# A change to a kernel

A Trainium2 kernel in Tile. Each change is traced through the code before it is run; then its result is given, and at the end why.

## The inputs

From the reference program:

~~~python
D_MODEL = 1024
BATCH = 1
SEQ = 2048
DEPTH = 1
GRID_W = 64
ROPE_THETA = 10000.0
Q_BLOCK = 128
EPS = 1e-6
MLA_HEADS = 8
Q_LORA = 384
KV_LORA = 256
MLA_NOPE = 64
MLA_ROPE = 32
MLA_V = 64
MLA_QK = MLA_NOPE + MLA_ROPE
GQA_HEADS = 8
GQA_KV_HEADS = 2
GQA_HD = 64
IN_SPLITS = (Q_LORA, KV_LORA, MLA_ROPE, GQA_HEADS * GQA_HD, GQA_KV_HEADS * GQA_HD, GQA_KV_HEADS * GQA_HD)
IN_WIDTH = sum(IN_SPLITS)
MLA_OUT = MLA_HEADS * MLA_V
GQA_OUT = GQA_HEADS * GQA_HD
MIX_WIDTH = MLA_OUT + GQA_OUT
D_FF = int(math.ceil((8 * D_MODEL / 3) / 256) * 256)
kernel_name = "hybrid_mla_gqa_axial_encoder_block"
_drawn_inputs = setup_inputs
def setup_inputs(seed: int = 0) -> dict:
    key = jax.random.key(seed)
    ks = jax.random.split(key, 20)
    L = DEPTH
    def w(k, shape, fan_in):
        return jax.random.normal(k, shape, jnp.float32) * (fan_in ** -0.5)
    def gain(k, n):
        return 1.0 + 0.02 * jax.random.normal(k, (L, n), jnp.float32)
    return {
        "x": jax.random.normal(ks[0], (BATCH, SEQ, D_MODEL), jnp.float32),
        "norm1_g": gain(ks[1], D_MODEL),
        "w_in": w(ks[2], (L, D_MODEL, IN_WIDTH), D_MODEL),
        "q_a_norm_g": gain(ks[3], Q_LORA),
        "w_q_b": w(ks[4], (L, Q_LORA, MLA_HEADS * MLA_QK), Q_LORA),
        "kv_a_norm_g": gain(ks[5], KV_LORA),
        "w_kv_b": w(ks[6], (L, KV_LORA, MLA_HEADS * (MLA_NOPE + MLA_V)), KV_LORA),
        "mla_q_norm_g": gain(ks[7], MLA_QK),
        "mla_k_norm_g": gain(ks[8], MLA_QK),
        "gqa_q_norm_g": gain(ks[9], GQA_HD),
        "gqa_k_norm_g": gain(ks[10], GQA_HD),
        "mla_out_norm_g": gain(ks[11], MLA_OUT),
        "gqa_out_norm_g": gain(ks[12], GQA_OUT),
        "w_o": w(ks[13], (L, MIX_WIDTH, D_MODEL), MIX_WIDTH),
        "norm2_g": gain(ks[14], D_MODEL),
        "w_gate": w(ks[15], (L, D_MODEL, D_FF), D_MODEL),
        "w_up": w(ks[16], (L, D_MODEL, D_FF), D_MODEL),
        "w_down": w(ks[17], (L, D_FF, D_MODEL), D_FF),
    }
def setup_inputs(seed=0):
    import zlib
    import numpy as np
    out = dict(_drawn_inputs(seed))
    spreads = {}
    factors = {'q_a_norm_g': 5.767,
     'kv_a_norm_g': 2.945,
     'mla_q_norm_g': 5.577,
     'mla_k_norm_g': 4.836,
     'gqa_q_norm_g': 4.744,
     'gqa_k_norm_g': 4.756,
     'mla_out_norm_g': 5.149,
     'gqa_out_norm_g': 5.424,
     'norm2_g': 5.124}
    for name, (base, spread) in spreads.items():
        noise = np.random.default_rng([zlib.crc32(name.encode()), seed]).standard_normal(out[name].shape)
        drawn = base * np.exp(spread * noise) if base else spread * noise
        out[name] = __import__('jax').numpy.asarray(drawn.astype(out[name].dtype))
    for name, factor in factors.items():
        out[name] = (out[name] * factor).astype(out[name].dtype)
    return out
~~~

## The kernel

This version passes the check below. Parts that the changes do not touch are left out, as marked.

~~~python
import math
from contextlib import ExitStack
import numpy as np
import concourse.bass as bass
import concourse.tile as tile
from concourse import mybir
from concourse.masks import make_identity
from concourse._compat import with_exitstack
F32 = mybir.dt.float32
F32R = mybir.dt.float32r
BF16 = mybir.dt.bfloat16
AF = mybir.ActivationFunctionType
ALU = mybir.AluOpType
AX = mybir.AxisListType
PSUM = bass.MemoryType.PSUM
DRAM = bass.MemoryType.DRAM
P = 128
S = 2048
NT = S // P
D = 1024
KD = D // P
QL, KVL, ROPE, NOPE, QK, VD = 384, 256, 32, 64, 96, 64
H = 8
HD = 64
GKV = 2
FF = 2816
NF = FF // P
NP = NF // 2
EPS = 1e-6
GRID_W = 64
TAB = 2 * HD + 2 * ROPE
VW = 130
CH = 512
LK = H * QK
NCH = S // CH
def _bc(ap, axis, shape):
    return ap.unsqueeze(axis).to_broadcast(shape)
@with_exitstack
def hybrid_block_kernel(
# ... lines 40 to 45 left out
):
# ... lines 47 to 51 left out
    dram = ctx.enter_context(tc.tile_pool(name="dram", bufs=1, space=DRAM))
    const = ctx.enter_context(tc.tile_pool(name="const", bufs=1))
    d_qh = dram.tile([H, QK, S], F32, name="d_qh")
    d_ql = dram.tile([H, QK, S], F32, name="d_ql")
    d_kh = dram.tile([H, QK, S], F32, name="d_kh")
    d_kl = dram.tile([H, QK, S], F32, name="d_kl")
    d_gqh = dram.tile([H, HD, S], F32, name="d_gqh")
    d_gql = dram.tile([H, HD, S], F32, name="d_gql")
    d_gkh = dram.tile([GKV, HD, S], F32, name="d_gkh")
    d_gkl = dram.tile([GKV, HD, S], F32, name="d_gkl")
    d_v = dram.tile([H + GKV, P, NT, VW], F32, name="d_v")
    d_t = dram.tile([2, P, 2 * LK], F32, name="d_t")
    d_one = dram.tile([1, S], F32, name="d_one")
    d_x1 = dram.tile([NT, P, D], F32, name="d_x1")
    d_h = dram.tile([NCH, P, KD, CH], F32, name="d_h")
    d_s = dram.tile([2, 7, P, KD // 2, CH], F32, name="d_s")
    d_a = dram.tile([2, 7, NP, P, CH], F32, name="d_a")
    d_w = dram.tile([7, NP, P, CH], F32, name="d_w")
    ident = const.tile([P, P], F32, name="ident")
    make_identity(nc, ident)
    ones = const.tile([P, 1], F32, name="ones")
# ... lines 73 to 75 left out
    BANKS = {"sc": 4, "mx": 2, "px": 1, "py": 1}
    TURN = ["sc", "mx", "px", "sc", "sc", "mx", "sc", "py"]
    turn = [0]
    def pst(tag=None):
        uid[0] += 1
        if "a" in pools:
            return pools["a"].tile([P, CH], F32, tag="pa", name=f"pa_{uid[0]}")
        if tag is None:
            tag = TURN[turn[0] % len(TURN)]
            turn[0] += 1
        return pools["b"].tile([P, CH], F32, tag=tag, name=f"{tag}_{uid[0]}", bufs=BANKS[tag])
    def store(dst, src):
        nc.sync.dma_start(dst, src.bitcast(F32))
    def fetch(dst, src):
        nc.sync.dma_start(dst.bitcast(F32), src)
    NG = 23
    C_QA, C_KVA, C_MO, C_GO, C_N2, C_Q, C_K, C_IN = 0, 3, 5, 9, 13, 21, 22, 23
    gcol = const.tile([P, NG + KD], F32, name="gcol")
    grq = const.tile([P, ROPE], F32, name="grq")
    grk = const.tile([P, ROPE], F32, name="grk")
    ggq = const.tile([P, HD], F32, name="ggq")
    ggk = const.tile([P, HD], F32, name="ggk")
    nc.scalar.dma_start(ggq, gqa_q_norm_g[0].partition_broadcast(P))
    nc.scalar.dma_start(ggk, gqa_k_norm_g[0].partition_broadcast(P))
    def load_gains():
        for g, c, n in ((q_a_norm_g, C_QA, 3), (kv_a_norm_g, C_KVA, 2), (mla_out_norm_g, C_MO, 4),
                        (gqa_out_norm_g, C_GO, 4), (norm2_g, C_N2, 8)):
            nc.sync.dma_start(grow[c:c + n, :], g.rearrange("o (k p) -> (o k) p", p=P))
        nc.sync.dma_start(grow[C_Q:C_Q + 1, 0:NOPE], mla_q_norm_g[:, 0:NOPE])
        nc.sync.dma_start(grow[C_K:C_K + 1, 0:NOPE], mla_k_norm_g[:, 0:NOPE])
        nc.sync.dma_start(grq, mla_q_norm_g[0, NOPE:QK].partition_broadcast(P))
        nc.sync.dma_start(grk, mla_k_norm_g[0, NOPE:QK].partition_broadcast(P))
    small = ctx.enter_context(tc.tile_pool(name="small", bufs=4))
    def rstd_of(dst, v):
        uid[0] += 1
        t = small.tile([P, 16], F32, tag="rt", name=f"rt_{uid[0]}")[:, 0:dst.shape[-1]]
        nc.scalar.activation(out=t, in_=v, func=AF.Sqrt)
        nc.vector.reciprocal(dst, t)
        nc.vector.tensor_tensor(out=v, in0=v, in1=dst, op=ALU.mult)
        nc.vector.scalar_tensor_tensor(out=t, in0=v, scalar=-0.5, in1=dst, op0=ALU.mult, op1=ALU.mult)
        nc.vector.scalar_tensor_tensor(out=dst, in0=t, scalar=1.5, in1=dst, op0=ALU.add, op1=ALU.mult)
    def rstd(dst, src, mul, add, op=ALU.mult):
        uid[0] += 1
        v = small.tile([P, 16], F32, tag="rv", name=f"rv_{uid[0]}")[:, 0:dst.shape[-1]]
        nc.vector.tensor_scalar(out=v, in0=src, scalar1=mul, scalar2=add, op0=op, op1=ALU.add)
        rstd_of(dst, v)
    def split_w(hi, lo, raw, col):
        nc.scalar.activation(out=hi, in_=raw, func=AF.Copy, scale=gcol[:, col:col + 1])
        nc.vector.scalar_tensor_tensor(out=lo, in0=raw, scalar=gcol[:, col:col + 1], in1=hi,
                                       op0=ALU.mult, op1=ALU.subtract)
    def mm3(dst, ah, al, bh, bl, first, last):
        nc.tensor.matmul(dst, ah, bh, start=first, stop=False)
        nc.tensor.matmul(dst, ah, bl, start=False, stop=False)
        nc.tensor.matmul(dst, al, bh, start=False, stop=last)
    def transpose_split(hi, lo, src, n):
        for b0 in range(0, n, 4):
            m = min(4, n - b0)
            tp = pst()
            for j in range(m):
                nc.tensor.transpose(tp[:, j * P:(j + 1) * P], src[:, (b0 + j) * P:(b0 + j + 1) * P], ident)
            hv = hi[:, b0:b0 + m, :].rearrange("p a b -> p (a b)")
            lv = lo[:, b0:b0 + m, :].rearrange("p a b -> p (a b)")
            nc.scalar.copy(hv, tp[:, 0:m * P])
            nc.vector.tensor_tensor(out=lv, in0=tp[:, 0:m * P], in1=hv, op=ALU.subtract)
    a_in, a_rest, a_ps = ExitStack(), ExitStack(), ExitStack()
    awg = a_in.enter_context(tc.tile_pool(name="awg", bufs=1))
    grow1 = awg.tile([KD, P], F32, name="grow1")
    grow = awg.tile([NG, P], F32, name="grow")
    nc.scalar.dma_start(grow1, norm1_g.rearrange("o (k p) -> (o k) p", p=P))
    nc.vector.memset(grow, 1.0)
    awm = a_rest.enter_context(tc.tile_pool(name="awm", bufs=1, side="right"))
    aw = a_rest.enter_context(tc.tile_pool(name="aw", bufs=1, side="right"))
    a1 = a_rest.enter_context(tc.tile_pool(name="a1", bufs=1, side="right"))
    a2 = a_rest.enter_context(tc.tile_pool(name="a2", bufs=2, side="right"))
    pools["a"] = a_ps.enter_context(tc.tile_pool(name="pa", bufs=8, space=PSUM))
    def gain_cols(src, c, n):
        gps = pst()
        nc.tensor.transpose(gps[:, 0:n], src, ident[:n, :n])
        nc.vector.tensor_copy(gcol[:, c:c + n], gps[:, 0:n])
    WIN, WGQ = 1440, 672
    wgh, wgl = ([awg.tile([P, WIN - WGQ], F32R, name=f"wg{e}{k}") for k in range(KD)] for e in "hl")
    wmh, wml = ([awm.tile([P, WGQ], F32R, name=f"wm{e}{k}") for k in range(KD)] for e in "hl")
    wqh = [aw.tile([P, H * QK], F32R, name=f"wqh{k}") for k in range(3)]
    wql = [aw.tile([P, H * QK], F32R, name=f"wql{k}") for k in range(3)]
    wkh = [aw.tile([P, H * P], F32R, name=f"wkh{k}") for k in range(2)]
    wkl = [aw.tile([P, H * P], F32R, name=f"wkl{k}") for k in range(2)]
    STB = 4
    slots = [("stg", a2, 2)] * 2 + [("st", a1, STB)] * STB
    slot = [0]
    def load_w(w, k, c0, hi, lo, col):
        tag, pool, bufs = slots[slot[0] % len(slots)]
        slot[0] += 1
        n = hi.shape[-1]
        raw = pool.tile([P, n], F32, tag=tag, name=f"raw_{col}_{k}_{c0}", bufs=bufs)
        nc.sync.dma_start(raw, w[k * P:(k + 1) * P, c0:c0 + n])
        split_w(hi, lo, raw, col)
    st = {}
    LAST = NT - 1
    def a_load(t):
        d = st[t] = {}
        d["x"] = xt = a2.tile([P, D], F32, tag="x", name=f"x_{t}")
        nc.sync.dma_start(xt, x[t * P:(t + 1) * P, :])
    def a_tab(t):
        d = st[t]
        d["tab"] = tab = a2.tile([P, TAB], F32, tag="tab", name=f"tab_{t}", bufs=3)
        nc.sync.dma_start(tab, rope_tab[t * P:(t + 1) * P, :])
    def a_t1(t, part):
        d = st[t]
        if part == 0:
            d["ss"] = ss = a2.tile([P, 5], F32, tag="ss", name=f"ss_{t}", bufs=3)
            for e, c in ((0, 0), (1, 4)):
                junk = a1.tile([P, CH], F32, tag="junk", name=f"jx{e}_{t}")
                nc.scalar.activation(out=junk, in_=d["x"][:, e * CH:(e + 1) * CH], func=AF.Square, scale=D ** -0.5,
                                     accum_out=ss[:, c:c + 1])
            d["xh"] = a1.tile([P, KD, P], F32R, tag="xh", name=f"xh_{t}", bufs=2)
            d["xl"] = a1.tile([P, KD, P], F32R, tag="xl", name=f"xl_{t}", bufs=2)
        ks = slice(4 * part, 4 * part + 4)
        transpose_split(d["xh"][:, ks], d["xl"][:, ks], d["x"][:, 4 * part * P:(4 * part + 4) * P], 4)
    P_GQA = (("pg", 672, 512), ("pv", 1184, 256))
    P_MLA = (("pc", 0, 384), ("pk", 384, 288))
    def a_p(ts, chunks):
        for t in ts:
            for nm, c0, n in chunks:
                st[t][nm] = pst()
        todo = [(k, t, c) for t in ts for c in chunks for k in range(KD)]
        if len(ts) > 1:
            todo.sort(key=lambda e: e[0])
        for k, t, (nm, c0, n) in todo:
            d = st[t]
            wh, wl, o = (wgh, wgl, c0 - WGQ) if c0 >= WGQ else (wmh, wml, c0)
            mm3(d[nm][:, 0:n], d["xh"][:, k, :], d["xl"][:, k, :],
                wh[k][:, o:o + n], wl[k][:, o:o + n], k == 0, k == KD - 1)
            if k < KD - 1 or nm not in ("pc", "pk"):
                continue
            ss, pt = d["ss"], d[nm]
            junk = a1.tile([P, CH], F32, tag="junk", name=f"j{nm}_{t}")
            if nm == "pc":
                d["craw"] = craw = a2.tile([P, 672], F32, tag="craw", name=f"craw_{t}")
                nc.scalar.copy(craw[:, 0:384], pt[:, 0:384])
                sums = ((0, QL, QL, 1),)
            else:
                nc.scalar.copy(d["craw"][:, 384:672], pt[:, 0:288])
                sums = ((0, KVL, KVL, 2), (KVL, 288, QK, 3))
            for b0, b1, m, c in sums:
                nc.scalar.activation(out=junk[:, b0:b1], in_=pt[:, b0:b1], func=AF.Square, scale=m ** -0.5,
                                     accum_out=ss[:, c:c + 1])
    def a_scal1(t):
        d = st[t]
        d["r"] = r = a2.tile([P, 8], F32, tag="r", name=f"r_{t}", bufs=3)
# ... lines 225 to 227 left out
        for nm, g in (("tq", ggq), ("tk", ggk)):
            d[nm] = tg = a2.tile([P, 2 * HD], F32, tag=nm, name=f"{nm}_{t}")
# ... lines 230 to 235 left out
    def a_scal2(t):
        d = st[t]
        ss, r = d["ss"], d["r"]
        rstd(r[:, 5:7], ss[:, 1:3], r[:, 1:2], EPS)
        nc.vector.tensor_scalar(out=r[:, 4:5], in0=ss[:, 3:4], scalar1=r[:, 1:2], scalar2=EPS,
                                op0=ALU.mult, op1=ALU.add)
        nc.vector.tensor_scalar(out=r[:, 5:7], in0=r[:, 5:7], scalar1=r[:, 0:1], scalar2=None,
                                op0=ALU.mult)
        d["r2"] = r2 = a2.tile([P, 2], F32, tag="r2", name=f"r2_{t}", bufs=3)
        nc.vector.tensor_tensor(out=r2, in0=r[:, 5:7], in1=r[:, 5:7], op=ALU.mult)
    def rope(src, cc, sn, nh, dim, nm, scratch=None):
        if scratch is None:
            scratch = a1.tile([P, H, HD], F32, tag="t2", name=f"t2_{nm}")[:, 0:nh, 0:dim]
# ... lines 249 to 258 left out
    def head_sums(dst, src, nh, dim, nm, n):
        junk = a1.tile([P, CH], F32, tag="junk", name=f"jh_{nm}")
        jv = junk[:, 0:nh * dim].rearrange("p (h d) -> p h d", d=dim)
        nc.scalar.activation(out=jv, in_=src, func=AF.Square, scale=n ** -0.5)
        nc.vector.tensor_reduce(out=dst, in_=jv, axis=AX.X, op=ALU.add)
    def scaled(dst, src, r, hs, nh, dim):
        nc.vector.scalar_tensor_tensor(out=dst, in0=src, scalar=r, in1=_bc(hs, 2, [P, nh, dim]),
                                       op0=ALU.mult, op1=ALU.mult)
    def a_gqa(t):
        d = st[t]
        r = d["r"]
        d["gqo"] = gqo = a1.tile([P, H, HD], F32, tag="gqo", name=f"gqo_{t}", bufs=2)
        d["gko"] = gko = a1.tile([P, GKV, HD], F32, tag="gko", name=f"gko_{t}", bufs=2)
        hs = a2.tile([P, H + GKV], F32, tag="hs", name=f"hs_{t}")
# ... lines 273 to 281 left out
    def a_gv(t):
        d = st[t]
        r = d["r"]
        d["vst"] = vst = a2.tile([P, H + GKV, VW], F32R, tag="stg", name=f"vst_{t}")
        nc.gpsimd.memset(vst[:, :, P:VW].bitcast(F32), 1.0)
        gv = d["pv"][:, P:2 * P].rearrange("p (h d) -> p h d", d=VD)
        nc.scalar.activation(out=vst[:, H:, VD:P], in_=gv, func=AF.Copy, scale=r[:, 0:1])
        nc.vector.scalar_tensor_tensor(out=vst[:, H:, 0:VD], in0=gv, scalar=r[:, 0:1],
                                       in1=vst[:, H:, VD:P], op0=ALU.mult, op1=ALU.subtract)
    def a_t3(t):
        d = st[t]
        if t < LAST:
            d["ch"] = a1.tile([P, 5, P], F32R, tag="ch", name=f"ch_{t}")
            d["cl"] = a1.tile([P, 5, P], F32R, tag="cl", name=f"cl_{t}")
        else:
            d["ch"] = a1.tile([P, KD, P], F32R, tag="xh", name=f"ch_{t}", bufs=2)
            d["cl"] = a1.tile([P, KD, P], F32R, tag="xl", name=f"cl_{t}", bufs=2)
        transpose_split(d["ch"], d["cl"], d["craw"], 5)
    def keep(t, c, src):
        nc.sync.dma_start(d_t[t - LAST + 1, :, c:c + LK], src.rearrange("p h d -> p (h d)"))
    def a_q1(t, banks=(None, None), mid=()):
        d = st[t]
        tab, r = d["tab"], d["r"]
        d["qo"] = a1.tile([P, H, QK], F32, tag="qo", name=f"qo_{t}")
        d["hq"] = hs = a2.tile([P, 2 * H], F32, tag="hq", name=f"hq_{t}")
        d["kp"] = kp = a2.tile([P, 1, ROPE], F32, tag="kp", name=f"kp_{t}")
# ... lines 308 to 336 left out
    def a_q(t):
        a_q1(t)
        hs = st[t]["hq"][:, 0:H]
        rstd(hs, hs, st[t]["r2"][:, 0:1], EPS)
        a_q2(t)
    def a_kv1(t, banks=(None, None)):
        d = st[t]
        d["ko"] = a1.tile([P, H, QK], F32, tag="ko", name=f"ko_{t}")
# ... lines 345 to 381 left out
    def a_kv(t, banks=(None, None)):
        a_kv1(t, banks)
        a_v(t)
        hs = st[t]["hq"][:, H:2 * H]
        rstd(hs, hs, st[t]["r2"][:, 1:2], st[t]["r"][:, 4:5])
        a_kv2(t)
    def a_qkv(t, mid):
# ... lines 389 to 392 left out
        v = small.tile([P, 16], F32, tag="rv", name=f"rvqk_{t}")
# ... lines 394 to 402 left out
    def behind(u):
        with tc.issue_after(rows0[0].ins):
            keep_v(kept.pop(0))
    def keep_v(t):
        store(d_v[0:H, :, t, :].rearrange("h p c -> p h c"), st[t]["vst"][:, 0:H])
    late = []
    T4 = {"q": ("qo", C_Q, d_qh, d_ql), "k": ("ko", C_K, d_kh, d_kl)}
    def t4_mm(t, nm, b0, bank=None):
        tp = pst(bank)
        for j in range(4):
            nc.tensor.transpose(tp[0:QK, j * P:(j + 1) * P], st[t][T4[nm][0]][:, b0 + j, :], ident)
        return tp
    def t4_parts(tp, nm, b0, hi, lo, which):
        g = gcol[0:QK, T4[nm][1]:T4[nm][1] + 1]
        hv = hi[:, b0:b0 + 4, :].rearrange("p a b -> p (a b)")
        lv = lo[:, b0:b0 + 4, :].rearrange("p a b -> p (a b)")
        if which == "h":
            nc.scalar.activation(out=hv, in_=tp[0:QK, :], func=AF.Copy, scale=g)
        else:
            nc.vector.scalar_tensor_tensor(out=lv, in0=tp[0:QK, :], scalar=g, in1=hv,
                                           op0=ALU.mult, op1=ALU.subtract)
    def t4_store(t, nm, hi, lo):
        tok = slice(t * P, (t + 1) * P)
        _, _, dh, dl = T4[nm]
        store(dh[:, :, tok].rearrange("h p s -> p h s"), hi)
        store(dl[:, :, tok].rearrange("h p s -> p h s"), lo)
    def a_t4m(t, which="qk"):
        for nm in which:
            hi = a1.tile([QK, H, P], F32R, tag="st", name=f"{nm}sh_{t}", bufs=STB)
            lo = a1.tile([QK, H, P], F32R, tag="st", name=f"{nm}sl_{t}", bufs=STB)
            for b0 in range(0, H, 4):
                tp = t4_mm(t, nm, b0)
                for which in "hl":
                    t4_parts(tp, nm, b0, hi, lo, which)
            t4_store(t, nm, hi, lo)
    def a_t4g(t):
        d = st[t]
        tok = slice(t * P, (t + 1) * P)
        hi = a1.tile([P, 5, P], F32R, tag="gst0", name=f"gsh_{t}")
        lo = a1.tile([P, 5, P], F32R, tag="gst1", name=f"gsl_{t}")
# ... lines 443 to 462 left out
    def a_next(t):
        if t < NT:
            a_load(t)
            a_tab(t)
    def load_in(ks, cut):
        c0, hi, lo = cut
        for k in ks:
            load_w(w_in, k, c0, hi[k], lo[k], C_IN + k)
    CUT_GQA, CUT_MLA = (WGQ, wgh, wgl), (0, wmh, wml)
    a_load(0)
    for part in range(2):
        a_t1(0, part)
    gain_cols(grow1, C_IN, KD)
    load_in((0,), CUT_GQA)
    a_load(1)
    load_in((1,), CUT_GQA)
    for part in range(2):
        a_t1(1, part)
    load_in(range(2, KD), CUT_GQA)
    for t in range(2):
        a_tab(t)
# ... lines 484 to 486 left out
    a_load(2)
    load_in(range(2, KD), CUT_MLA)
    load_gains()
    one = a1.tile([1, CH], F32, tag="junk", name="one")
# ... lines 491 to 557 left out
    op = c_stack.enter_context(tc.tile_pool(name="op", reuse_waits="tile", bufs=2))
    bs = b_stack.enter_context(tc.tile_pool(name="bs", reuse_waits="tile", bufs=2))
    UN = NT // 2
    QHB, QLB = 3, 2
    EXB, PHB, PLB = 3, 5, 6
    AHEAD = 24
    EARLY = 16
    LATE = 29.4
    HEADAT = 12
    GQA = dict(
        S=-1.6, E=-0.05, C=0.6, B=1.2, Cq=0.85, Bp=1.9, A=1.4, M=1.7, R=0.65, Sh=1.6, Sc=1.9, px=5.45,
        py=7.45, X=0.6, Y=0.75, Z=0.7, T=0.1, H=2.5, L=3.5,
        dx=[0.3, -0.3, -0.5, -0.5, -0.3, 0.0, -0.3, -0.6, -0.6, -0.35, -0.35, -0.35, -0.35, 0.1, 0.0, -0.4],
        dy=[0.6, 0.55, 0.35, 0.35, 0.35, 0.35, 0.35, 0.35, 0.35, 0.35, 0.1, 0.1, 0.1, 0.1, 0.1, 0.1],
        sums=[6, 7])
    MLA = dict(
        S=-1.75, E=-0.05, C=0.7, B=1.4, Cq=0.8, Bp=1.4, A=1.35, M=-4.1, R=0.5, Sh=1.6, Sc=1.2, px=5.9,
        py=7.35, X=1.0, Y=1.1, Z=0.75, T=0.1, H=4.2, L=4.6,
        dx=[0.0, -0.5, -0.5, -0.5, -1.0, 0.5, -0.2, -0.65, -0.85, -1.15, -1.15, -1.15, -1.15, -1.15, -0.65, -1.15],
        dy=[0.1, -0.15, -0.15, -0.15, -0.15, -0.15, -0.15, -0.35, -0.4, -0.4, -0.65, -0.45, -0.65, 0.05, -0.65, -0.65],
        sums=[])
    ORDER = list(range(H, 2 * H)) + list(range(H))
    CHUNKS = len(ORDER) * NCH
    TOTAL = CHUNKS * NT
    WOAT = ((TOTAL - 60, 8), (TOTAL - 40, 8), (TOTAL - 20, 20.9), (TOTAL - 18, 18.95))
    heads, shared, late_v = {}, {}, []
    def load_head(n):
# ... lines 585 to 587 left out
        if h < H:
            hd["kh"] = kh = op.tile([QK + 1, S], F32R, tag="op0", name=f"kh_{h}")
            hd["kl"] = kl = op.tile([QK, S], F32R, tag="op1", name=f"kl_{h}")
# ... lines 591 to 593 left out
        else:
# ... lines 595 to 599 left out
            else:
                hd["kk"] = kk = op.tile([P, S], F32R, tag="op0", name=f"kk_{h}")
                hd["k1"] = k1 = op.tile([HD + 1, S], F32R, tag="op1", name=f"k1_{h}")
# ... lines 603 to 613 left out
        if one is not None:
            fetch(one, d_one)
            hd["v"] = v = op.tile([P, NT, VW], F32R, tag="opv", name=f"v_{h}")
# ... lines 617 to 625 left out
    def load_q(u, lo):
        n, c = divmod(u, NCH)
        def get(dst, src):
            eng = nc.gpsimd if (u, lo) in ((QLB - 1, 1), (QHB - 1, 0)) else nc.sync
            eng.dma_start(dst.bitcast(F32), src)
        h = ORDER[n]
        cs = slice(c * CH, (c + 1) * CH)
        if lo:
            ql = bs.tile([QK, CH], F32R, tag="ql", name=f"ql_{u}", bufs=QLB)
            qs[u, 1] = ql
            if h < H:
                get(ql, d_ql[h, :, cs])
            else:
                get(ql[0:HD, :], d_gql[h - H, :, cs])
        else:
            qh = bs.tile([P, CH], F32R, tag="qh", name=f"qh_{u}", bufs=QHB)
            qs[u, 0] = qh
            if h < H:
                get(qh[0:QK, :], d_qh[h, :, cs])
            else:
                get(qh[0:HD, :], d_gqh[h - H, :, cs])
                get(qh[HD:P, :], d_gqh[h - H, :, cs])
    cms, pms, pcs, scs, exs, phs, pls = {}, {}, {}, {}, {}, {}, {}
    accs, pxs, pys, o65s, pts = {}, {}, {}, {}, {}
    def mla(u):
        return heads_mla[u // NCH]
    heads_mla = [h < H for h in ORDER]
    def pace(u):
        return MLA if mla(u) else GQA
    def row_sum(i):
        return i % UN in (pace(i // UN)["sums"] if i >= UN else (1, 3, 5, 7))
    def tail_sum(i):
        return row_sum(i) or i >= TOTAL // 2 - 3
    def block(m):
        u, r = divmod(m, NT)
        return (u, r % 4, r // 4) if u == 0 else (u, r // 4, r % 4)
    def max_mm(m):
        u, qt, kc = block(m)
        hd = heads[u // NCH]
        if m % NT == 0:
            cms[u] = (bs.tile([P, 4, 4], F32, tag="cm", name=f"cm_{u}"),
                      bs.tile([P, 4], F32, tag="cx", name=f"cx_{u}"))
# ... lines 668 to 675 left out
    def max_reduce(m):
        u, qt, kc = block(m)
        cm, cx = cms[u]
        nc.vector.tensor_reduce(out=cm[:, qt, kc:kc + 1], in_=pms.pop(m), axis=AX.X, op=ALU.max)
        if m % NT == NT - 1:
            nc.vector.tensor_reduce(out=cx, in_=cm, axis=AX.X, op=ALU.max)
    def shift_mm(u):
        pcs[u] = pc = pst("mx" if u else "sc")
        nc.tensor.transpose(pc[0:4, 0:P], cms.pop(u)[1], ident)
    def shift_row(u):
        cr = bs.tile([4, P], F32R, tag="cr", name=f"cr_{u}")
        nc.scalar.activation(out=cr, in_=pcs.pop(u)[0:4, 0:P], func=AF.Copy, scale=-1.0)
        dst = qs[u, 0][QK:QK + 1, :] if mla(u) else qs[u, 1][HD:HD + 1, :]
        row = nc.scalar.dma_start(dst.bitcast(F32).rearrange("o (a b) -> o a b", a=4), cr.bitcast(F32))
        if u == 0:
            rows0.append(row)
# ... lines 692 to 705 left out
    def expo(g):
        i, e = divmod(g, 2)
        out = scs[g]
        if row_sum(i):
            if e == 0:
                exs[i] = bw.tile([P, 2, CH], F32, tag="ex", name=f"ex_{i}", bufs=EXB)
            out = exs[i][:, e]
        nc.scalar.activation(out=out, in_=scs.pop(g) if row_sum(i) else out, func=AF.Exp,
                             scale=(QK if mla(g // NT) else HD) ** -0.5)
    def part(tiles, tag, i, bufs):
        if i not in tiles:
            tiles[i] = bw.tile([P, 2, CH], F32R, tag=tag, name=f"{tag}_{i}", bufs=bufs)
        return tiles[i]
    def high(g):
        i, e = divmod(g, 2)
        nc.scalar.copy(part(phs, "ph", i, PHB)[:, e], scs[g])
    def low(g):
        i, e = divmod(g, 2)
        nc.vector.tensor_tensor(out=part(pls, "pl", i, PLB)[:, e], in0=scs.pop(g), in1=phs[i][:, e],
                                op=ALU.subtract)
    def high_unit(i):
        nc.scalar.copy(part(phs, "ph", i, PHB), exs[i])
    def low_unit(i):
        nc.gpsimd.tensor_tensor(out=part(pls, "pl", i, PLB), in0=exs.pop(i), in1=phs[i], op=ALU.subtract)
    def add(i):
        u = i // UN
        ph = phs[i]
        if u not in accs:
# ... lines 734 to 737 left out
        else:
            acc = bw.tile([P, 2, CH], F32, tag="acc", name=f"acc_{u}")
            nc.gpsimd.tensor_tensor(out=acc, in0=accs[u], in1=ph, op=ALU.add)
            accs[u] = acc,
        if all(tail_sum(k) for k in range(i + 1, (u + 1) * UN)):
            acc = accs[u][0]
            nc.gpsimd.tensor_tensor(out=acc[:, 0], in0=acc[:, 0], in1=acc[:, 1], op=ALU.add)
    def sum_high(u):
        accs[u] = accs[u][0], bw.tile([P, 2, CH], F32R, tag="ap", name=f"ap_{u}", bufs=1)
        acc, ap = accs[u]
        nc.scalar.copy(ap[:, 0], acc[:, 0])
    def sum_low(u):
        acc, ap = accs[u]
        nc.gpsimd.tensor_tensor(out=ap[:, 1], in0=acc[:, 0], in1=ap[:, 0], op=ALU.subtract)
    def sum_mm(u):
        ap = accs.pop(u)[1]
        for e in range(2):
            nc.tensor.matmul(pys[u][0:VD + 1, :], tail1, ap[:, e], start=False, stop=False)
    def pv_high(g):
        u, kt = divmod(g, NT)
        if kt == 0:
            pxs[u] = pst("px")
        v = heads[u // NCH]["v"]
        nc.tensor.matmul(pxs[u], v[:, kt, 0:P], phs[g // 2][:, g % 2], start=kt == 0, stop=kt == NT - 1)
    def pv_low(g):
        u, kt = divmod(g, NT)
        i, e = divmod(g, 2)
        if kt == 0:
            pys[u] = pst("py")
        v, py = heads[u // NCH]["v"], pys[u][0:VD + 1, :]
        if tail_sum(i):
            nc.tensor.matmul(py, tail1, phs[i][:, e], start=False, stop=False)
        nc.tensor.matmul(py, v[:, kt, VD:P + 1], pls[i][:, e], start=kt == 0, stop=kt == NT - 1)
        if e == 1:
            phs.pop(i)
            pls.pop(i)
    def out_copy(u):
        nc.scalar.copy(xs_[u % 2][0:VD, :], pxs[u][VD:P, :])
    def out_x(u):
        xs = xs_[u % 2]
        nc.vector.tensor_tensor(out=xs[0:VD, :], in0=pxs.pop(u)[0:VD, :], in1=xs[0:VD, :], op=ALU.add)
    def out_y(u):
        o65s[u] = o65 = bw.tile([VD + 1, CH], F32, tag="o65", name=f"o65_{u}")
        nc.vector.tensor_tensor(out=o65, in0=pys.pop(u)[0:VD + 1, :], in1=xs_[u % 2], op=ALU.add)
    def out_keep(u):
        n, c = divmod(u, NCH)
        h = ORDER[n]
        o65 = o65s.pop(u)
        eng = nc.gpsimd if u == CHUNKS - 1 else nc.sync
        eng.dma_start(sg[c][8 * h:8 * h + 8, :], o65[VD:VD + 1, :].rearrange("o (a b) -> o a b", a=8))
        eng.dma_start(o_t[c][(h % 2) * VD:(h % 2 + 1) * VD, h // 2, :], o65[0:VD, :])
    def norm_parts(c):
        rg[c] = rc, rp = [sp.tile([P, n, CH // 8], dt, tag=f"rg{n}", name=f"rg{n}_{c}")
                          for n, dt in ((1, F32), (2, F32R))]
        nc.vector.reciprocal(rc[:, 0], sg[c])
        nc.scalar.copy(rp[:, 0], rc[:, 0])
    def norm_low(c):
        rc, rp = rg[c]
        nc.vector.tensor_tensor(out=rp[:, 1], in0=rc[:, 0], in1=rp[:, 0], op=ALU.subtract)
    def norm_rows(c):
        rp = rg.pop(c)[1]
        for e in range(2):
            dst = rows_[c % 2][e * HD:e * HD + 2 * H, :].rearrange("p (a b) -> p a b", a=8)
            nc.sync.dma_start(dst.bitcast(F32), rp[:, e].bitcast(F32))
    rg, bcs, sqs, sums2 = {}, {}, {}, {}
    def spread(c, k):
        bcs[c, k] = bc = pst("mx")
        nc.tensor.matmul(bc, sel[:, k, :], rows_[c % 2], start=True, stop=True)
    def norm(c, k):
        o = o_t[c][:, k, :]
        nc.vector.tensor_tensor(out=o, in0=o, in1=bcs.pop((c, k)), op=ALU.mult)
    def square(c, k):
        sqs[c, k] = sq = scratch("as", f"sq_{c}_{k}")
        nc.scalar.activation(out=sq, in_=o_t[c][:, k, :], func=AF.Square)
    def square_add(c, k):
        g, e = divmod(k, 4)
        if e == 0:
            return
        if e == 1:
            sums2[c, g] = scratch("sm", f"sm_{c}_{g}")
            one = sqs.pop((c, k - 1))
        else:
            one = sums2[c, g]
        eng = nc.vector if c == 0 else nc.gpsimd
        eng.tensor_tensor(out=sums2[c, g], in0=one, in1=sqs.pop((c, k)), op=ALU.add)
    wo = []
    raws = {}
    def load_wo(k):
        raws[k] = raw = (bw if k < 4 else cw).tile([P, D], F32, tag="ex" if k < 4 else "raw", name=f"wr_{k}",
                                                   bufs=EXB if k < 4 else 2)
        nc.sync.dma_start(raw, w_o[k * P:(k + 1) * P, :])
    def split_wo(k):
        wt = (op if k < 4 else gp).tile([P, 2, D], F32R, tag=f"op{k % 2}", name=f"wo_{k}")
        wo.append(wt)
        split_w(wt[:, 0], wt[:, 1], raws.pop(k), C_MO + k)
    cst = {}
    stat = {}
    def stat_mm(c):
        stat[c] = pt = pst("mx")
        for t in range(4):
            for g in range(2):
                nc.tensor.matmul(pt[:, 2 * t + g:2 * t + g + 1], sums2[c, g][:, t * P:(t + 1) * P], ones,
                                 start=True, stop=True)
    def stat_root(c):
        pt = stat[c]
        stat[c] = r = sp.tile([P, 8], F32, tag="st", name=f"st_{c}", bufs=2)
        rstd(r, pt[:, 0:8], 1.0 / CH, EPS)
    def c_mix(t):
        d = cst[t] = {}
        ms = op.tile([P, 2, KD, P], F32R, tag="opv", name=f"ms_{t}")
        d["mh"], d["ml"] = ms[:, 0], ms[:, 1]
        d["o"] = o = o_t[t // 4][:, :, t % 4 * P:(t % 4 + 1) * P]
        split(d["mh"], d["ml"], o)
    mixed = {}
    def c_mm(t, g, n):
        d = cst[t]
        cs = slice(n * CH, (n + 1) * CH)
        mixed[t, g, n] = pt = pst()
        for k in range(4 * g, 4 * g + 4):
            mm3(pt, d["mh"][:, k, :], d["ml"][:, k, :], wo[k][:, 0, cs], wo[k][:, 1, cs],
                k == 4 * g, k == 4 * g + 3)
    def split(hi, lo, src):
        nc.scalar.copy(hi, src)
        nc.vector.tensor_tensor(out=lo, in0=src, in1=hi, op=ALU.subtract)
    def norm_consts(room):
        nc.gpsimd.memset(room.bitcast(F32), 0.0)
        sel = room[:, 0:KD * P].rearrange("p (k r) -> p k r", k=KD)
        rows_ = [room[:, KD * P + e * CH:KD * P + (e + 1) * CH] for e in range(2)]
        for e in range(2):
            ps = slice(e * HD, e * HD + 2 * H)
            nc.gpsimd.tensor_copy(sel[ps].rearrange("p k (b r) -> p (k b) r", b=2),
                                  _bc(ident[ps, e * HD:e * HD + 2 * H], 2, [2 * H, 2 * H, HD]))
        return sel, rows_
    def max_block(m):
        max_mm(m)
        max_reduce(m)
    room = [op.tile([P, S], F32R, tag=f"op{e}", name=f"room{e}") for e in range(2)]
    room.append(op.tile([P, 2 * LK], F32, tag="opv", name="room2"))
    def late_load(t):
        nc.gpsimd.dma_start(room[2], d_t[t - LAST + 1])
        st[t]["qo"], st[t]["ko"] = (room[2][:, c:c + LK].rearrange("p (h d) -> p h d", d=QK) for c in (0, LK))
    banks = {}
    def late_mm(t, nm, b0):
        banks[t, nm, b0] = t4_mm(t, nm, b0, "mx")
    def late_part(t, nm, b0, which):
        hi, lo = (room["qk".index(nm)][0:QK].rearrange("p (s h c) -> p s h c", s=2, c=P)[:, i] for i in range(2))
        t4_parts(banks[t, nm, b0], nm, b0, hi, lo, which)
        if b0 > 0 and which == "l":
            t4_store(t, nm, hi, lo)
    load_head(0)
    for u in range(QHB - 1):
        load_q(u, 0)
    for u in range(QLB - 1):
        load_q(u, 1)
    a_gqa(LAST)
# ... lines 893 to 920 left out
    pools["b"] = ctx.enter_context(tc.tile_pool(name="pb", reuse_waits="tile", bufs=1, space=PSUM))
# ... lines 922 to 924 left out
    manual.enter_context(tc.manual_schedule(engines={engines.PE, engines.Activation, engines.DVE, engines.Pool}))
    a_qkv(LAST, (shift_mm, shift_row, behind))
    keep_v(LAST)
    a_rest.close()
    os_ = ctx.enter_context(tc.tile_pool(name="os", reuse_waits="tile", bufs=4, side="right"))
    o_t = [os_.tile([P, KD, CH], F32, tag="o", name=f"o_{c}") for c in range(NCH)]
    sp = ctx.enter_context(tc.tile_pool(name="sp", reuse_waits="tile", bufs=1, side="right"))
    sg = [sp.tile([P, CH // 8], F32, name=f"sg{c}") for c in range(NCH)]
    b0 = b_stack.enter_context(tc.tile_pool(name="b0", reuse_waits="tile", bufs=1))
    bw = b_stack.enter_context(tc.tile_pool(name="bw", reuse_waits="tile", bufs=2))
    for tag, bufs in (("as", 3), ("sm", 2)):
        bw.tile([P, CH], F32, tag=tag, name=f"{tag}_ring", bufs=bufs)
    bw.tile([P, 2, CH], F32R, tag="ap", name="ap_ring", bufs=1)
    bw.tile([VD + 1, CH], F32, tag="o65", name="o65_ring")
    for tag, bufs in (("ph", PHB), ("pl", PLB), ("ex", EXB)):
        bw.tile([P, 2, CH], F32R if tag != "ex" else F32, tag=tag, name=f"{tag}_ring", bufs=bufs)
    sel, rows_ = norm_consts(b0.tile([P, 2 * KD * P], F32R, name="sel"))
    def scratch(tag, name):
        return bw.tile([P, CH], F32, tag=tag, name=name, bufs={"as": 3, "sm": 2}[tag])
    tail1 = b0.tile([P, VD + 1], F32R, name="tail1")
    nc.gpsimd.memset(tail1[:, 0:VD].bitcast(F32), 0.0)
    nc.gpsimd.memset(tail1[:, VD:VD + 1].bitcast(F32), 1.0)
    xs_ = [b0.tile([VD + 1, CH], F32, name=f"xs{i}") for i in range(2)]
# ... lines 948 to 950 left out
    def at(key, fn, *args):
        key = max(key, latest.get(fn, key))
        latest[fn] = key
        ops.append((key, len(ops), fn, args))
        return key
    for g in range(TOTAL):
        u, kt = divmod(g, NT)
        i, q = g // 2, pace(u)
        at(g + q["S"], score, g)
        at(g + q["E"], expo, g)
# ... lines 961 to 979 left out
    for m in range(EARLY, TOTAL):
        u = m // NT
        q = pace(u)
        k = m - AHEAD + q["M"] if u > 1 else 0.7 * (m - NT) - 0.5
        at(k, max_mm, m)
        k = at(k + q["R"], max_reduce, m)
        if m % NT == NT - 1:
            k = at(k + (q["Sh"] if u > 1 else 0.6), shift_mm, u)
# ... lines 988 to 990 left out
    for u in range(CHUNKS):
        if u >= QHB - 1:
            at(NT * (u - QHB + 1) + 1.2, load_q, u, 0)
        if u >= QLB - 1:
            at(NT * (u - QLB + 1) + 1.2, load_q, u, 1)
    for n, t in enumerate((LAST - 1, LAST)):
        k = LATE + 4 * n * NT
        at(k - 11, late_load, t)
        for i, (nm, b0) in enumerate(((nm, b0) for nm in "qk" for b0 in (0, 4))):
# ... lines 1000 to 1002 left out
    for fn, key in ((norm_parts, 0.0), (norm_low, 0.7), (norm_rows, 0.8)):
        at(TOTAL - 34 + key, fn, 0)
    for k in range(KD):
        at(TOTAL - 27.4 + 2.5 * k, spread, 0, k)
        at(TOTAL - 26.6 + 2.5 * k, norm, 0, k)
        at(TOTAL + 1.3 + 0.5 * k, square, 0, k)
        at(TOTAL + 2.1 + 0.5 * k, square_add, 0, k)
    at(TOTAL - 5.5, c_mix, 0)
    at(TOTAL + 4.0, c_mix, 1)
    for e in range(4):
        at(TOTAL + 6.6 + 2 * e, c_mm, e // 2, 0, e % 2)
    at(TOTAL + 13, stat_mm, 0)
    for k in range(4):
        at(WOAT[k][0], load_wo, k)
# ... lines 1017 to 1022 left out
    gp = c_stack.enter_context(tc.tile_pool(name="gp", reuse_waits="tile", bufs=2))
    HK = KD // 2
    LEFT = {1: 0, 2: 1, 4: 3}
    RIGHT = {1: 0, 2: 2, 3: 3}
    LSUM = {5: (2, 3, ALU.add), 6: (-5, 0, ALU.subtract), 7: (0, 2, ALU.subtract), 3: (1, -6, ALU.subtract)}
    RSUM = {5: (1, 0, ALU.subtract), 6: (3, -5, ALU.subtract), 7: (3, 1, ALU.subtract), 4: (2, -6, ALU.subtract)}
    def block_sum(eng, out, form, block, earlier):
        x, y, op = form
        return eng.tensor_tensor(out=out, in0=block(x) if x >= 0 else earlier[-x],
                                 in1=block(y) if y >= 0 else earlier[-y], op=op)
    hraw = {}
    def load_h(T):
        for kh in range(2):
            hraw[T, kh] = hr = os_.tile([P, HK, 2, CH], F32, tag="o", name=f"hr_{T}_{kh}")
            for th in range(2):
                nc.sync.dma_start(hr[:, :, th, :], d_h[2 * T + th, :, kh * HK:(kh + 1) * HK, :])
    early = {}
    def token_sum(T, i, q):
        early[i] = acc = fw.tile([P, CH], F32, tag="ss", name=f"ss_{T}_{i}_{q}")
        block_sum(nc.gpsimd, acc, RSUM[i], lambda blk: hraw[T, blk // 2][:, q, blk % 2, :], early)
        nc.sync.dma_start(d_s[T, i - 1, :, q, :], acc)
    fw = ctx.enter_context(tc.tile_pool(name="fw", reuse_waits="tile", bufs=2, side="right"))
    c1 = c_stack.enter_context(tc.tile_pool(name="c1", reuse_waits="tile", bufs=1))
    gn2 = c1.tile([P, D], F32, name="gn2")
    x1_ = [c1.tile([P, D], F32, name=f"x1_{e}") for e in range(2)]
    cw = c_stack.enter_context(tc.tile_pool(name="cw", reuse_waits="tile", bufs=2))
    with tc.manual_schedule(engines={engines.Activation, engines.DVE}):
        for k in range(4, KD):
            load_wo(k)
            if k == 6:
# ... lines 1053 to 1055 left out
    sel, rows_ = norm_consts(fw.tile([P, 2, KD, P], F32R, tag="raw", name="sel2").rearrange("p a k r -> p (a k r)"))
    def scratch(tag, name):
        return fw.tile([P, HK, P], F32, tag={"as": "as", "sm": "al"}[tag], name=name,
                       bufs={"as": 4, "sm": 5}[tag]).rearrange("p k r -> p (k r)")
    def norm_ahead(c):
        norm_parts(c)
        norm_low(c)
        norm_rows(c)
    def c_norm(c, ks):
        for k in ks:
            for fn in (spread, norm, square, square_add):
                fn(c, k)
    def c_stat(t):
        d = cst[t]
        d["ss"] = c1.tile([P, 2], F32, tag="css", name=f"css_{t}", bufs=4)
        d["x1"] = x1_[t % 2]
        nc.sync.dma_start(d["x1"], x[t * P:(t + 1) * P, :])
    def c_proj(t):
# ... lines 1074 to 1085 left out
        h2 = d["o"]
        xv, gv = (e.rearrange("p (k c) -> p k c", k=KD) for e in (x1, gn2))
        nc.scalar.activation(out=h2, in_=xv, func=AF.Square, accum_out=ss[:, 0:1])
        rstd(ss[:, 1:2], ss[:, 0:1], 1.0 / D, EPS)
# ... lines 1090 to 1092 left out
    def c_h2(t):
        d = cst.pop(t)
        hs = fw.tile([P, KD, P], F32, tag="hs", name=f"hs_{t}", bufs=1)
        for b0 in (0, 4):
            tp = pst()
            for j in range(4):
                nc.tensor.transpose(tp[:, j * P:(j + 1) * P], d["h2"][:, b0 + j, :], ident)
            nc.scalar.copy(hs[:, b0:b0 + 4, :].rearrange("p a b -> p (a b)"), tp)
        b, o = divmod(t * P, CH)
        nc.sync.dma_start(d_h[b, :, :, o:o + P], hs)
# ... lines 1103 to 1126 left out
    cp = ctx.enter_context(tc.tile_pool(name="cp", reuse_waits="tile", bufs=11, side="right"))
    with tc.tile_pool(name="gu", reuse_waits="tile", bufs=1) as gu:
        bop, raws, cs = {}, {}, {}
        def tokens_operand(T, i):
            if T == 0:
                if i in (4, 3):
                    b = os_.tile([P, 2, HK, CH], F32R, tag="o", name=f"b{i}")
                    bop[i] = b[:, 0], b[:, 1]
                else:
                    bop[i] = tuple(gu.tile([P, HK, CH], F32R, name=f"b{i}{e}") for e in "hl")
            hi, lo = bop[i]
            st_ = os_.tile([P, HK, CH], F32, tag="o", name=f"hs_{T}_{i}")
# ... lines 1139 to 1145 left out
        def load_gu(j, nm, T):
            w = w_gate if nm == "g" else w_up
            raws[nm] = raw = fw.tile([P, 2, KD, P], F32, tag="raw", name=f"r{nm}_{T}_{j}")
            for fh in range(2):
                f = j + fh * NP
                nc.sync.dma_start(raw[:, fh], w[:, f * P:(f + 1) * P].rearrange("(k p) c -> p k c", p=P))
        sums, banks = {}, {}
        def product(T, j, nm, i):
            raw = raws[nm]
            def block(blk):
                return raw[:, blk // 2, (blk % 2) * HK:(blk % 2 + 1) * HK, :]
            eng = nc.gpsimd if nm == "g" else nc.vector
            ah = fw.tile([P, HK, P], F32R, tag="ah", name=f"ah_{nm}{T}_{j}_{i}", bufs=5)
            al = fw.tile([P, HK, P], F32R, tag="al", name=f"al_{nm}{T}_{j}_{i}", bufs=5)
            if i in LEFT:
                src = block(LEFT[i])
            else:
                prev = {k: sums.get((nm, k)) for k in (5, 6)}
                if i == 3:
                    src = prev[6]
                else:
                    src = fw.tile([P, HK, P], F32, tag="as", name=f"as_{nm}{T}_{j}_{i}", bufs=4)
                sums[nm, i] = src
                made = block_sum(eng, src, LSUM[i], block, prev)
                if nm == "g":
                    sums["made"] = made
            split(ah, al, src)
            banks[nm, i] = pt = pst()
# ... lines 1174 to 1176 left out
            def c(n):
                if (nm, n) not in cs:
                    cs[nm, n] = cp.tile([P, CH], F32, tag="c", name=f"c{nm}_{T}_{j}_{n}")
                return cs[nm, n]
            def add(n, m, k):
                nc.vector.tensor_tensor(out=c(n), in0=c(m), in1=banks[nm, k], op=ALU.add)
# ... lines 1183 to 1198 left out
        GU_ORDER = (1, 5, 6, 7, 2, 4, 3)
        def finish(T, j):
# ... lines 1201 to 1207 left out
            for i in (1, 4, 2, 5, 7, 6, 3):
                if i in LEFT:
                    acc = act[LEFT[i]]
                else:
                    done[i] = acc = cp.tile([P, CH], F32, tag="c", name=f"ga_{T}_{j}_{i}")
# ... lines 1213 to 1215 left out
        def load_wv(k):
            wvs[k] = wv = os_.tile([P, 4, CH], F32, tag="o", name=f"wv_{k}")
            for fh in range(2):
                f = k + fh * NP
                nc.sync.dma_start(wv[:, 2 * fh:2 * fh + 2, :].rearrange("p a b -> p (a b)"), w_down[f * P:(f + 1) * P, :])
        def down_sum(k, i):
            early[i] = acc = fw.tile([P, CH], F32, tag="ss", name=f"ws_{k}_{i}")
            block_sum(nc.gpsimd, acc, RSUM[i], lambda blk: wvs[k][:, blk, :], early)
            nc.sync.dma_start(d_w[i - 1, k], acc)
        HALF = NP // 2
# ... lines 1226 to 1232 left out
        for T in range(2):
            aside = asides[T]
            every, nth = (NP - 2) * 14 // len(aside), 0
            for j in range(NP):
# ... lines 1237 to 1249 left out
                else:
                    for nm in "gu":
                        for i in GU_ORDER:
                            product(T, j, nm, i)
                            nth += 1
                            if aside and nth % every == 0:
                                fn, *args = aside.pop(0)
                                with tc.issue_after(sums["made"].ins):
                                    fn(*args)
                if T == 0 or not last:
                    finish(T, j)
    with tc.tile_pool(name="dg", reuse_waits="tile", bufs=6) as dg:
        D_ORDER = (1, 6, 2, 7, 5, 4, 3)
        steps = [(T, i, k) for T in range(2) for i in D_ORDER for k in range(NP)]
        raws = {}
        def load_step(n):
            T, i, k = steps[n]
            raws[n] = rw, rt = [dg.tile([P, CH], F32, tag=f"raw{e}", name=f"r{e}_{T}_{i}_{k}") for e in "wt"]
            if i in RSUM:
                nc.sync.dma_start(rw, d_w[i - 1, k])
            else:
                fh, dh = divmod(RIGHT[i], 2)
                f = k + fh * NP
                nc.sync.dma_start(rw, w_down[f * P:(f + 1) * P, dh * CH:(dh + 1) * CH])
            nc.sync.dma_start(rt, d_a[T, i - 1, k])
        AHEAD_D = 5
# ... lines 1276 to 1278 left out
        for T in range(2):
            xc = [os_.tile([P, 4, D], F32, tag="o", name=f"xc_{T}_{th}") for th in range(2)]
# ... lines 1281 to 1283 left out
            u = dg.tile([P, 4, CH], F32, tag="u", name=f"u_{T}", bufs=1)
            def cv(blk, j):
                return xc[blk // 2][:, j, (blk % 2) * CH:(blk % 2 + 1) * CH]
            def add(blk, acc, last):
                th, dh = divmod(blk, 2)
                for j in range(4):
                    c = cv(blk, j)
                    nc.vector.tensor_tensor(out=c, in0=c, in1=acc[j], op=ALU.add)
                    if last:
                        t = 8 * T + 4 * th + j
                        nc.sync.dma_start(out[t * P:(t + 1) * P, dh * CH:(dh + 1) * CH], c)
            for i in D_ORDER:
                acc = [pst() for _ in range(4)]
                for k in range(NP):
# ... lines 1298 to 1301 left out
                    for e, raw in zip("wt", raws.pop(n)):
                        hi = dg.tile([P, CH], F32R, tag=f"{e}h", name=f"{e}h_{T}_{i}_{k}")
                        lo = dg.tile([P, CH], F32R, tag=f"{e}l", name=f"{e}l_{T}_{i}_{k}")
# ... lines 1305 to 1331 left out
def _rope_table():
    def angles(d_rot):
        d_ax = d_rot // 2
        inv = np.float32(10000.0) ** (-(np.arange(0, d_ax, 2, dtype=np.float32) / np.float32(d_ax)))
        rows = S // GRID_W
        row = np.repeat(np.arange(rows, dtype=np.float32), GRID_W)
        col = np.tile(np.arange(GRID_W, dtype=np.float32), rows)
        return [row[:, None] * inv[None, :], col[:, None] * inv[None, :]]
    parts = []
    for d_rot in (HD, ROPE):
# ... lines 1342 to 1345 left out
        parts += c + s
    return np.ascontiguousarray(np.concatenate(parts, axis=1).astype(np.float32))
_INS = ["x", "norm1_g", "w_in", "q_a_norm_g", "w_q_b", "kv_a_norm_g", "w_kv_b",
        "mla_q_norm_g", "mla_k_norm_g", "gqa_q_norm_g", "gqa_k_norm_g",
        "mla_out_norm_g", "gqa_out_norm_g", "w_o", "norm2_g", "w_gate", "w_up", "w_down"]
_OUTS = [((1, S, D), "float32")]
def kernel(**inputs):
# ... lines 1353 to 1357 left out
    for name, a in feeds:
        arrays[f"in_{name}_dram"] = a
        args.append(nc.dram_tensor(f"in_{name}_dram", a.shape, mybir.dt.from_np(a.dtype), kind="ExternalInput").ap())
    for i, (shape, dtype) in enumerate(_OUTS):
        dt = mybir.dt.from_np(np.dtype(dtype))
        args.append(nc.dram_tensor(f"out_{i}_dram", shape, dt, kind="ExternalOutput").ap())
    with tile.TileContext(nc) as tc:
        hybrid_block_kernel(tc, *args)
    r = _run(nc, [arrays], core_ids=[0])
    return r.results[0]["out_0_dram"]
~~~

## The check

Each version is built for the chip and then run in the instruction-level simulator with its race detector on. The run must end, and the outputs must be finite and agree with the reference within bounds. A version can fail by a data race, a semaphore race, a deadlock, NaN or inf, wrong values, a read of memory that it has not written, or a refusal by the build. The simulator fills memory that was never written with NaN and refuses most reads of bytes that still belong to an earlier tile. Tile gives a tile its slot at its first write; tiles of one tag take their slots in the order in which the code first writes them, while other ready work may be reordered; a deadlock over slots is found when the kernel is built. The race detector takes semaphore waits and drains, with what follows from them, as order. Queue order serves between TensorE's matmuls and transposes, except in the row-tile case below; on another engine it does not order a compute instruction's write after an earlier compute instruction's read, whatever the distance. It also counts as data races, when nothing orders them, two engines on one PSUM bank and 32-partition quadrant, reads included; two matmuls from different row tiles of one tiling mode into one bank and quadrant; and two Pool instructions in which different Q7 cores both read or both write the same 16 partitions, the cores being counted from each operand's start partition. A wait on an engine's compute instruction covers its earlier compute instructions. Most reads of SBUF or PSUM bytes last written under another tensor's name are refused, padding included.

## Change 1, to the kernel above

~~~diff
--- before.py
+++ after.py
@@ -653,7 +653,7 @@
     def pace(u):
         return MLA if mla(u) else GQA
     def row_sum(i):
-        return i % UN in (pace(i // UN)["sums"] if i >= UN else (1, 3, 5, 7))
+        return i % UN in (pace(i // UN)["sums"] if i >= UN else (0, 1, 3, 5, 7))
     def tail_sum(i):
         return row_sum(i) or i >= TOTAL // 2 - 3
     def block(m):
@@ -980,11 +980,11 @@
     for m in range(EARLY, TOTAL):
         u = m // NT
         q = pace(u)
-        k = m - AHEAD + q["M"] if u > 1 else 0.7 * (m - NT) - 0.5
+        k = m - AHEAD + q["M"] if u > 1 else 0.57 * (m - NT) + 1.2
         at(k, max_mm, m)
         k = at(k + q["R"], max_reduce, m)
         if m % NT == NT - 1:
-            k = at(k + (q["Sh"] if u > 1 else 0.6), shift_mm, u)
+            k = at(k + (q["Sh"] if u > 1 else 0.5), shift_mm, u)
             at(k + (q["Sc"] if u > 1 else 1.0), shift_row, u)
     for n in range(1, len(ORDER)):
         at((n - 1) * NCH * NT + HEADAT if n > 1 else -99, load_head, n)
~~~

### Trace

1. Hunks in order.
   - `row_sum`: for u = 0 the set goes from (1, 3, 5, 7) to (0, 1, 3, 5, 7). Pair 0 (g = 0, 1) changes path. It touches tag "ex" (EXB = 3), the Exp output, the high/low path, the Pool sum, and the "py" bank through `tail_sum`.
   - Keys for u = 1 of `max_mm` and `max_reduce`: 0.7·(m−16)−0.5 becomes 0.57·(m−16)+1.2. It touches tag "mx", and through the chained keys also `shift_mm` and `shift_row`.
   - `shift_mm` offset for u = 1 goes from 0.6 to 0.5. It touches "mx", and "cr" through `shift_row`.

2. Pair 0, exponent side. `expo(0)` has e = 0, so it allocates `exs[0]` and writes half 0; `expo(1)` writes half 1. The reader is `high_unit`/`low_unit` in place of `high`/`low`, chosen by calls in left-out lines. Is there a slot jam on "ex"? The u = 0 units using it are now 0, 1, 3, 5, 7, so unit 5 takes the slot of unit 0, whose `low_unit(0)` does `exs.pop(i)`. Unit 5 starts at g = 10, long after pair 0. The printed lines show no cycle. `low_unit` runs on Pool with SBUF operands only, which is legal.

3. Pair 0, sum side. `tail_sum(0)` is `row_sum(0) or ...`, now true, so by its purpose unit 0 is summed by TensorE instead of by `add`. Units left for the Pool accumulator are 2, 4, 6. The first branch, `if u not in accs:`, is partly left out and not guessed at; its printed test goes by u, not by i = 0. The last-add test after unit 6 finds only unit 7, a tail unit, as before.

4. Does the TensorE sum of unit 0 survive in py? Trips of `pv_low` for u = 0:
   - g = 0: kt = 0, i = 0, e = 0. `pys[u] = pst("py")`. `tail_sum(0)` is true, so `matmul(py, tail1, phs[0][:, 0], start=False)` comes first. Then `matmul(py, v[:, 0, VD:P + 1], pls[0][:, 0], start=kt == 0 ...)` has start = True on the same py, 65 partitions by 512 columns.
   - g = 1: kt = 1. The tail matmul adds, and the v matmul has start = False, so both stay.
   - g = 15: tail for unit 7, then the last v matmul with stop = True.
   
   The Trainium skill (PSUM page) states that a `first_mm` matmul clears the bits over its bank and quadrants and overwrites its output, and that matmuls complete in program order. The second matmul of g = 0 covers exactly the same output, so the first one's result is discarded.

5. What was discarded? `tail1` has zeros in columns 0 to 63 and 1.0 in column 64, so row 64 of py loses the sum over keys 0..127 of the high part of exp. The v matmul restores only the low part, through the 1.0 in column 128 of v. Numerators keep these keys: `pv_high(0)` still adds their high parts to px.

6. Could another line add the missing sum? `add(0)` would, if a left-out line still called it. The split is by `tail_sum`: `add`'s last-unit test counts only units outside it, and `pv_low` handles those inside it. Calling both for unit 1 would count it twice, so an extra `add(0)` is not to be expected. `sum_mm` adds only the accumulator.

7. Had the old code the same hazard? Old tail units: 1, 3, 5, 7 for u = 0; 6, 7 for GQA; none for MLA; and 509, 510, 511 (TOTAL = 1024), which are 5, 6, 7 mod 8. None is 0 mod 8. Pair 0 of u = 0 is the first to meet start = True after its tail matmul.

8. Effect. ORDER[0] = 8, so the first GQA head, chunk 0, 512 queries. `out_y` takes row 64, `out_keep` sends it to sg[0], and `norm_parts` takes its reciprocal. Gains near 4.75 on both q and k make the softmax sharp, so queries whose largest key lies in 0..127 lose most of their denominator; others lose less. The results should be finite, since other keys still contribute.

9. The discarded matmul also meets whatever the py bank held. Its own sum is overwritten, so stale contents cannot reach the output. A refusal of that accumulate as a stale read is possible, but no printed line settles it.

10. Hunk 2 for u = 1: m = 16 at 1.2, m = 24 at 5.76, m = 31 at 9.75; reduce at 10.4, `shift_mm` at 10.9, `shift_row` at 11.9. Score of g = 16 is at 14.4, still later; `load_q(1, 1)` is at 1.2, before the row write. Keys stay increasing, so this closes.

11. Forecast: wrong values, certain on every schedule because one function issues both matmuls in this order. A stale-read refusal on the same matmul is the lesser possibility.

Verdict before the run: it gives wrong values (chance of passing: 3 in 100).

### Result

The version read memory that it had not written, or went out of bounds.

~~~text
RuntimeError: Attempt to read data for psum tensor py_481_6110 (id: 324) accessed memory that's potentially conflicting with
  - py_453_5900 (line 86, id: 297)
~~~

## Trying a fix

Steps 4 and 9 found it: `py_481_6110` is the tile of `pys[0]`; its first matmul, the `tail1` one with `start=False`, reads bank bytes still belonging to `py_453_5900`. The group's start must move to whichever matmul comes first, keeping unit 0's sum and covering every kt = 0.

~~~diff
--- before.py
+++ after.py
@@ -767,6 +767,6 @@
         v, py = heads[u // NCH]["v"], pys[u][0:VD + 1, :]
         if tail_sum(i):
-            nc.tensor.matmul(py, tail1, phs[i][:, e], start=False, stop=False)
-        nc.tensor.matmul(py, v[:, kt, VD:P + 1], pls[i][:, e], start=kt == 0, stop=kt == NT - 1)
+            nc.tensor.matmul(py, tail1, phs[i][:, e], start=kt == 0, stop=False)
+        nc.tensor.matmul(py, v[:, kt, VD:P + 1], pls[i][:, e], start=kt == 0 and not tail_sum(i), stop=kt == NT - 1)
         if e == 1:
             phs.pop(i)
~~~

For g = 0 the tail matmul now starts the group and overwrites all 65 rows, and the v matmul adds to them. Both name the same output, so no row stays unstarted. Other units keep their flags; engine order, tiles and space are unchanged, and the build had already passed. What remains is a fault hidden behind the first one, in the new keys or in the left-out calls for `add`, which looks small. Chance of passing: 88 in 100.

The patched version passed the check.

The run confirms the moved start flag: the refusal is gone and outputs agree, and the patched version was not run on a chip. It cures the fault, adds no order and gives up nothing of the change; pair 0 stays on the TensorE sum. The new u = 1 keys passed together with it. Step 9 did not find the fault outright; it called the refusal "possible". That the message's tile is `pys[0]` was a reading, which the pass supports.

## Why change 1 failed

The check refuses most reads of bytes last written under another tensor's name, and an accumulate reads its destination where the `has_written` bits are set. "py" has one buffer in `BANKS`, and the message shows that `py_453_5900` had written its bank before. Before the change no tail unit held kt = 0, so the start matmul always came first.

A chip would be harmed: by the PSUM page of the Trainium skill, a `first_mm` matmul overwrites its output, so the sum of steps 4 and 5 would be lost. Not run.

The trace in hindsight. Step 4 found the right pair of matmuls, but step 9 let the outcome go: "A refusal of that accumulate as a stale read is possible, but no printed line settles it." Printed places point to it: pool "pa" had eight one-bank buffers, so all eight PSUM banks, before pool "pb" opened, so an earlier owner of the bank was to be expected, and the stated check refuses the read.

The simulator stops at that matmul, before any output can be compared, so step 11 ranked the later symptom above the earlier one. The lost sum of steps 4 to 8 is a sound consequence by the PSUM page, not run; in the patched version the tail matmul opens the group and its sum stays. Step 7's counts hold. Step 10's new keys also stand in the patched version.

To carry over. When a change lets a start=False matmul run at a new index, check that it does not precede the start=True matmul of its fresh PSUM tile. If it does, the start=True matmul discards its sum where the two outputs overlap. If another tile's matmul wrote those bytes before and their `has_written` bits are still set, this simulator refuses the stale read before any wrong value can be compared.
